# A change to a kernel

A Trainium2 kernel in Tile. Each change is traced through the code before it is run; then its result is given, and at the end why.

## The inputs

From the reference program:

~~~python
D_MODEL = 1024
BATCH = 1
SEQ = 256
DEPTH = 1
CHUNK = 64
Q_BLOCK = 128
MIX_WIDTH = D_MODEL
HG_WIDTH = MIX_WIDTH // 2
HG_HEADS = 4
HG_DK = HG_WIDTH // HG_HEADS
FOX_WIDTH = MIX_WIDTH - HG_WIDTH
FOX_HEADS = 8
FOX_DH = FOX_WIDTH // FOX_HEADS
IN_COLS = 4 * HG_WIDTH + 3 * FOX_WIDTH + FOX_HEADS
N_EXPERT_GROUPS = 4
EXPERTS_PER_GROUP = 4
N_EXPERTS = N_EXPERT_GROUPS * EXPERTS_PER_GROUP
TOP_K = 2
EXPERT_HIDDEN = D_MODEL // 2
NORM_EPS = 1e-6
NEG_INF = -1e30
DEPTH_2 = 2
RMS_EPS = 1e-6
D_FF = 2816
SSD_WIDTH = D_MODEL
SSD_HEADDIM = 64
SSD_HEADS = SSD_WIDTH // SSD_HEADDIM
SSD_GROUPS = 2
SSD_HPG = SSD_HEADS // SSD_GROUPS
SSD_STATE = 128
SSD_CONV = 5
SSD_CHUNK = 128
SSD_XBC = SSD_WIDTH + 2 * SSD_GROUPS * SSD_STATE
MLA_HEADS = 8
MLA_Q_LORA = D_MODEL // 4
MLA_KV_LORA = D_MODEL // 8
MLA_NOPE = 64
MLA_ROPE = 32
MLA_QK = MLA_NOPE + MLA_ROPE
MLA_V = 64
MLA_WIDTH = MLA_HEADS * MLA_V
ROPE_BASE = 10000.0
ATTN_BLOCK = 128
CONV_WIDTH = D_MODEL // 2
CONV_K = 3
def setup_inputs(seed=0):
    out = dict(first_inputs(seed))
    for name, value in second_inputs(seed + 1).items():
        if name != "x":
            out[name + "_2"] = value
    return out
def setup_inputs(seed=0):
    import zlib
    import numpy as np
    out = dict(_drawn_inputs(seed))
    spreads = {}
    factors = {'hg_norm': 2.831,
     'b_expert': 3.204,
     'mla_q_norm_2': 2.732,
     'mla_k_head_norm_2': 2.678,
     'b_group': 3.161}
    for name, (base, spread) in spreads.items():
        noise = np.random.default_rng([zlib.crc32(name.encode()), seed]).standard_normal(out[name].shape)
        drawn = base * np.exp(spread * noise) if base else spread * noise
        out[name] = __import__('jax').numpy.asarray(drawn.astype(out[name].dtype))
    for name, factor in factors.items():
        out[name] = (out[name] * factor).astype(out[name].dtype)
    return out
~~~

## The kernel

This version passes the check below. Parts that the changes do not touch are left out, as marked.

~~~python
import math
from contextlib import ExitStack
import numpy as np
import concourse.bacc as bacc
import concourse.bass as bass
import concourse.tile as tile
from concourse import bass_utils, mybir
F32 = mybir.dt.float32
F32R = mybir.dt.float32r
BF16 = mybir.dt.bfloat16
I32 = mybir.dt.int32
AF = mybir.ActivationFunctionType
OP = mybir.AluOpType
AX = mybir.AxisListType
PSUM = bass.MemoryType.PSUM
P = 128
T = 256
TB = 2
D = 1024
KT = 8
CH = 2048
EPS = 1e-6
DFF = 2816
NEG = -1e30
AHEAD = 300
URGENT = 500
# ... lines 27 to 33 stand in the diff
    a = w[:, c0:c0 + n * P].reshape(k, P, n, P)
    return [np.ascontiguousarray(a[:, :, i].transpose(1, 0, 2)).reshape(P, k * P) for i in range(n)]
def _agroup(w, c0, n, kper):
    k = w.shape[0] // P
    a = w[:, c0:c0 + n].reshape(k, P, n)
    return [np.ascontiguousarray(a[i:i + kper].transpose(1, 0, 2)).reshape(P, kper * n)
            for i in range(0, k, kper)]
def _stack(chunks):
    return np.ascontiguousarray(np.stack(chunks))
def _pairs(bt):
    return [np.concatenate(bt[i:i + 2], axis=1) for i in range(0, len(bt), 2)]
def _cols(v):
    v = np.asarray(v).reshape(-1)
    return v.reshape(-1, P).T
def _colstacked(parts):
    off, outs, pos = {}, [], 0
    for name, a in parts:
        off[name] = (pos, a.shape[1])
        outs.append(a)
        pos += a.shape[1]
    return off, np.ascontiguousarray(np.concatenate(outs, axis=1))
def layout(inp):
    f = {k: np.asarray(v) for k, v in inp.items()}
    out = {}
    out["x"] = np.ascontiguousarray(f["x"].reshape(TB, P, D))
    w = f["w_in"][0]
    out["win"] = _stack(
        _pairs(_btiles(w, 512, 4)) + _pairs(_btiles(w, 0, 4))
        + _agroup(w, 1024, 512, 4) + _agroup(w, 1536, 512, 4)
        + _pairs(_btiles(w, 2048, 4)) + _pairs(_btiles(w, 2560, 4)) + _agroup(w, 3072, 512, 4))
    out["wout"] = _stack(_agroup(f["w_out"][0], 0, 1024, 2))
    moe = []
    for e in range(16):
        moe += _agroup(f["w_gate"][0, e], 0, 512, 4) + _agroup(f["w_up"][0, e], 0, 512, 4)
        moe += _agroup(f["w_down"][0, e], 0, 1024, 2)
    out["wmoe"] = _stack(moe)
    for nm in ("ffn1", "ffn2"):
        for l in range(2):
            g, u, d = (f[f"{nm}_w_{s}_2"][l] for s in ("gate", "up", "down"))
            gt, ut = _btiles(g, 0, 22), _btiles(u, 0, 22)
            dn = _agroup(d, 0, 1024, 2)
            ch = []
            for i in range(11):
                for j in (2 * i, 2 * i + 1):
                    ch.append(np.concatenate([gt[j], ut[j]], axis=1))
                ch.append(dn[i])
            out[f"{nm}_{l}"] = _stack(ch)
    for l in range(2):
        w = f["w_in_2"][l]
        conv = _btiles(w, 3008, 12)
        ch, cc = conv[0:4], conv[8:12]
        cb = conv[4:8]
        order = []
        for i in range(4):
            order += [ch[i], cc[i], cb[i]]
        wl = np.concatenate([w[:, 2592:2592 + 416], w[:, 2560:2592]], axis=1)
        out[f"win2_{l}"] = _stack(_pairs(_btiles(w, 1024, 12)) + _pairs(order) + _pairs(_btiles(w, 0, 8)))
        out[f"wlat_{l}"] = _stack(_agroup(wl, 0, 448, 4))
        wo = f["w_out_2"][l]
        half = lambda a: _agroup(wo[a:a + 512], 0, 512, 4) + _agroup(wo[a:a + 512], 512, 512, 4)
        out[f"wout2_{l}"] = _stack(half(1536) + _agroup(wo[:1024], 0, 1024, 2) + half(1024))
        out[f"wuq_{l}"] = _agroup(f["mla_w_uq_2"][l], 0, 768, 2)[0]
        out[f"wukv_{l}"] = np.ascontiguousarray(f["mla_w_ukv_2"][l])
    cp = [("final", _cols(f["final_norm"])), ("attn_norm", _cols(f["attn_norm"])), ("ffn_norm", _cols(f["ffn_norm"])),
          ("lb0", _cols(f["hg_lb_logits"][0])), ("lb1", _cols(f["hg_lb_logits"][1])),
          ("hg_norm", _cols(f["hg_norm"])), ("fox_norm", _cols(np.tile(f["fox_norm"][0], 2))),
          ("foxf", np.concatenate(_agroup(f["w_in"][0], 3584, 8, 8), 0)),
          ("wr", _agroup(np.concatenate([f["w_group"][0], f["w_expert"][0]], axis=1), 0, 20, 8)[0]),
          ("fox_b", np.pad(f["fox_f_bias"][0].reshape(8, 1), ((0, 120), (0, 0))))]
    for l in range(2):
        cp += [(f"ffn1_norm{l}", _cols(f["ffn1_norm_2"][l])), (f"ffn2_norm{l}", _cols(f["ffn2_norm_2"][l])),
               (f"mix_norm{l}", _cols(f["mix_norm_2"][l])),
               (f"cw{l}", np.concatenate([_cols(f["ssd_conv_w_2"][l, j]) for j in range(5)], axis=1)),
               (f"cb{l}", _cols(f["ssd_conv_b_2"][l])),
               (f"dsk{l}", _cols(np.repeat(f["ssd_d_2"][l], 64))),
               (f"ssd_norm{l}", _cols(f["ssd_norm_2"][l])),
               (f"q_norm{l}", _cols(f["mla_q_norm_2"][l])), (f"kv_norm{l}", _cols(f["mla_kv_norm_2"][l])),
               (f"o_norm{l}", _cols(f["mla_out_norm_2"][l])),
               (f"vw{l}", np.concatenate([_cols(f["conv_w_2"][l, j]) for j in range(3)], axis=1)),
               (f"v_norm{l}", _cols(f["conv_out_norm_2"][l]))]
# ... lines 114 to 169 left out
class Kern:
    def __init__(self, tc, ctx, io):
        self.tc, self.nc, self.ctx, self.io = tc, tc.nc, ctx, io
# ... lines 173 to 177 left out
        self.wp = ep(name="wp", bufs=1)
# ... lines 179 to 184 left out
        with tc.high_priority(offset=100000):
            self.half_X(0)
            nc.scalar.dma_start(self.cf[:, :P], io["cf"][:, :P])
            nc.scalar.dma_start(self.colt[:, :24], io["cols"][:, :24])
        self.turn, self.nmore, self.slots, self.fine = 0, 0, [], False
# ... lines 190 to 192 left out
    def half_X(self, h):
        s = slice(h * 512, (h + 1) * 512)
        for t in range(TB):
            self.nc.sync.dma_start(self.X[t][:, s], self.io["x"][t][:, s])
    def small_inputs(self):
        nc, rows = self.nc, self.io["rows"]
        nc.sync.dma_start(self.colt[:, 24:], self.io["cols"][:, 24:])
        nc.sync.dma_start(self.cf[:, P:], self.io["cf"][:, P:])
# ... lines 201 to 215 left out
        with self.tc.high_priority(offset=AHEAD):
# ... lines 217 to 253 left out
        return self.tc.high_priority(offset=URGENT)
# ... lines 255 to 317 left out
    def ffn(self, w, final=False):
        with self.tc.tile_pool(name="ffn", bufs=1) as fp:
            self._ffn(fp, self.io[w], final)
    def final_norm(self, fp):
        nc, rows = self.nc, self.io["rows"]
# ... lines 323 to 331 left out
    def _ffn(self, fp, ap, final):
# ... lines 333 to 338 left out
        for part in range(2):
            self.projB(first[part][:, :T], w, part * 1024, xh, xl, 0, 4)
        self.enter(1)
        for part in range(2):
            self.projB(first[part][:, :T], w, part * 1024, xh, xl, 4, 8)
# ... lines 344 to 361 left out
        def gate_up(j):
            w = self.load(ap[3 * (j // 2) + j % 2])
            ps = self.bank()
            for part in range(2):
                self.projB(ps[:, part * T:(part + 1) * T], w, part * 1024, xh, xl)
# ... lines 367 to 398 left out
    def projA(self, w_ap, xh, xl, tag="wk", between=None):
        ps = [self.bank(tag) for _ in range(TB)]
        for c in range(2):
            w = self.load(w_ap[c])
            for k in range(4):
                kk = c * 4 + k
                for t in range(TB):
                    ts = slice(t * P, (t + 1) * P)
                    self.mm3(ps[t], xh[kk][:, ts], xl[kk][:, ts], *w(k * 512, 512), kk == 0, kk == KT - 1)
# ... lines 408 to 410 left out
    def _block1(self, mp):
        nc, io = self.nc, self.io
        win, wout = io["win"], io["wout"]
# ... lines 414 to 426 left out
        with self.tc.high_priority(offset=AHEAD):
            self.small_inputs()
            nc.sync.dma_start(lev, io["lev"])
# ... lines 430 to 473 left out
        H = dict(kT=kT, b=b, qT=qT, lev=lev, S=mp.tile([P, 4, TB, P], F32, name="S"),
# ... lines 475 to 522 left out
        self.slots = [s for h in range(2) for s in zip(*self.half_parts(h))]
# ... lines 524 to 534 left out
        self.head_norm(mp, o, 4, P, post=post)
# ... lines 536 to 596 left out
    def fox_cum(self, mp, xh, xl, invb):
# ... lines 598 to 604 left out
        for k in range(KT):
            s = slice(k * 8, (k + 1) * 8)
            self.mm3(ps[:8, :T], fh[:, s], fl[:, s], xh[k], xl[k], k == 0, k == KT - 1)
# ... lines 608 to 620 left out
        nc.vector.tensor_tensor_scan(cum, self.ones[:8].to_broadcast([8, T]), x, 0.0, op0=OP.mult, op1=OP.add)
    def values65(self, mp):
        v = mp.tile([P, TB, 8 * 65 + 31], F32, name="v65", tag="v65")
        self.nc.gpsimd.memset(v[:, :, 520:], 0.0)
        for t in range(TB):
            self.nc.gpsimd.memset(self.v65(v, t)[:, :, 64:65], 1.0)
        return v
    def v65(self, v, t):
        return v[:, t, 0:520].rearrange("p (h d) -> p h d", h=8)
    def fox_e(self, h, n):
        return self.esel[:, h:h + 1].to_broadcast([P, n])
    def fox_head(self, a, h):
        return a[64 * (h % 2):64 * (h % 2) + 64, h // 2]
    def fox_steps(self, mp, fq, fk, fv, cum, o):
        nc = self.nc
        e, hd = self.fox_e, self.fox_head
        units = [(1, 0, 0), (1, 1, 0), (1, 0, 2), (1, 1, 2), (0, 0, 0), (0, 1, 0)]
        st = {}
        def heads(u):
            t, par, j0 = units[u]
            return t, (t + 1) * P, [par + 2 * (j0 + j) for j in range(4 - 2 * t)]
        def logits(u):
            t, n, hs = heads(u)
            if u == 0:
                st["nh"] = self.split_rows(0, 8, cum[2], -1.0)
            ps = self.bank()
            for j, h in enumerate(hs):
                r = ps[:, j * n:(j + 1) * n]
                nc.tensor.matmul(r, hd(fq, h)[:, t * P:(t + 1) * P], hd(fk, h)[:, :n], start=True, stop=False)
                nc.tensor.matmul(r, e(h, P), st["nh"][:, :n], start=False, stop=False)
                nc.tensor.matmul(r[:, n - P:], self.identb, self.maskb[1], start=False, stop=True)
            p = st["p", u] = self.t512(mp, "p")
            self.softmax(mp, p, ps, len(hs), 1.0)
        def turn(u):
            p = st.pop(("p", u))
            ps = self.bank()
            for i in range(4):
                s = slice(i * P, (i + 1) * P)
                nc.tensor.transpose(ps[:, s], p[:, s], self.ident)
            pt = st["t", u] = self.t512(mp, "pt")
            self.evacuate(pt, ps, u % 2)
        def values(u):
            t, n, hs = heads(u)
            pt = st.pop(("t", u))
            ps = self.bank()
            nb = t + 1
            for j, h in enumerate(hs):
                for s in range(nb):
                    i = j * nb + s
                    nc.tensor.matmul(ps[:, j * 96:(j + 1) * 96], pt[:, i * P:(i + 1) * P],
                                     fv[:, s, h * 65:h * 65 + 96], start=s == 0, stop=s == nb - 1)
            pair = o[:, t].rearrange("p (a two) d -> p a two d", two=2)
            _, par, j0 = units[u]
            self.normalise_heads(mp, pair[:, j0:j0 + len(hs), par], ps, len(hs))
        return logits, turn, values
    def more_raw(self, n):
        self.morectx = self.tc.tile_pool(name="more", bufs=1)
        self.more, self.nmore = self.morectx.__enter__(), n
    def fewer_raw(self):
        self.morectx.__exit__(None, None, None)
        self.nmore = 0
    def raw(self, more=None):
        if more is None:
            self.turn = (self.turn + 1) % (NRAW + self.nmore)
            more = self.turn < self.nmore
        if more:
            return self.more.tile([P, CH], F32, name="more", tag="more", bufs=NMORE)
        return self.wp.tile([P, CH], F32, name="raw", tag="raw", bufs=NRAW)
    def moe(self):
        with self.tc.tile_pool(name="moe", bufs=1) as mp:
            self._moe(mp)
    def fetch(self, c, kind):
        ap = self.io["wmoe"][c]
        if kind != "p":
            t = self.raw(kind == "m")
            self.nc.sync.dma_start(t, ap)
            return lambda a, n: t[:, a:a + n]
        parts = []
        for i, tag in enumerate(("hi", "lo")):
            h = self.wp.tile([P, 1024], F32, name=f"whole{i}", tag=tag, bufs=5)
            self.nc.sync.dma_start(h, ap[:, i * 1024:(i + 1) * 1024])
            parts.append(h)
        return lambda a, n: parts[a // 1024][:, a % 1024:a % 1024 + n]
    def whole(self, c, p):
        if p:
            return self.fetch(c, "p")
        if c in self.early:
            return self.early.pop(c)
        last = c >= 84
        n, self.wturn = self.wturn, self.wturn + 1
        kinds = WHOLE.replace("p", "") if last else WHOLE
        with self.tc.high_priority(offset=AHEAD):
            return self.fetch(c, kinds[n % len(kinds)])
    def moe_chunks(self):
        for i in range(9):
            if i < 8:
                for part in range(2):
                    for c in range(2):
                        for j in range(2):
                            yield 6 * (2 * i + j) + 2 * part + c
            if i:
                for c in range(2):
                    for j in range(2):
                        yield 6 * (2 * i - 2 + j) + 4 + c
    def moe_enter(self, n, t):
        nc = self.nc
        if n == 0 and t == 0:
            self.xT = [self.blk.tile([P, 4, T], F32, name="xrt", tag="C", bufs=2) for _ in range(2)]
            self.xtok, self.rps = [], []
        if t == 0:
            self.xtok.append([self.act.tile([P, TB, 512], F32R, name=f"xt{p}{n}", tag=f"x{p}{n}") for p in "hl"])
        hi, lo = self.xtok[n]
        x = self.X[t][:, n * 512:(n + 1) * 512]
        last = n == 1 and t == 1
        def turn(n, t):
            ps = self.bank()
            for k in range(4):
                nc.tensor.transpose(ps[:, k * P:(k + 1) * P], self.X[t][:, (4 * n + k) * P:(4 * n + k + 1) * P], self.ident)
            self.evacuate(self.xT[n][:, :, t * P:(t + 1) * P], ps.rearrange("p (k t) -> p k t", k=4), n == t)
        def route(n, t):
            if n == 0:
                self.rps.append(self.bank())
            for k in range(4 * n, 4 * n + 4):
                nc.tensor.matmul(self.rps[t][:20, :P], self.wr[:, k], self.xT[n][:, k - 4 * n, t * P:(t + 1) * P],
                                 start=k == 0, stop=k == KT - 1)
        if n == 0 and t == 1:
            turn(0, 0)
        if n == 1 and t == 0:
            turn(0, 1)
            route(0, 0)
            route(0, 1)
        if last:
            turn(1, 0)
            route(1, 0)
            turn(1, 1)
            route(1, 1)
        with self.urgent():
            nc.scalar.copy(hi[:, t], x)
            if not last:
                nc.vector.tensor_tensor(lo[:, t], x, hi[:, t].bitcast(F32), op=OP.subtract)
        if last:
            nc.vector.tensor_tensor(lo[:, t], x, hi[:, t].bitcast(F32), op=OP.subtract)
    def _moe(self, mp):
        nc = self.nc
        self.early, self.wturn = {}, EARLY
        with self.tc.high_priority(offset=1500):
            for i, c in zip(range(EARLY), self.moe_chunks()):
                self.early[c] = self.fetch(c, WHOLE[i])
        with self.urgent():
            inv = self.inv_rms()
            R = self.route(mp, inv)
        first = self.moe_pass(mp, R, 0)
        next(first)
        R["gp"] = self.gates(mp, R)
        n = nc.values_load(R["big"][0:1, 0:1], min_val=0, max_val=T)
        self.more_passes(mp, R, n, 1)
# ... lines 777 to 783 stand in the diff
                pass
            self.more_passes(mp, R, n, p + 1)
    def first_max(self, mp, name, p, n):
        nc = self.nc
        m = mp.tile([P, n, 1], F32, name=name + "m")
        nc.vector.tensor_reduce(m[:, :, 0], p, axis=AX.X, op=OP.max)
        sc = mp.tile([P, n, 4], F32, name=name + "s")
        nc.vector.tensor_tensor(sc, p, m.to_broadcast([P, n, 4]), op=OP.is_equal)
        nc.vector.tensor_tensor(sc, sc, self.cfs("w4").unsqueeze(1).to_broadcast([P, n, 4]), op=OP.mult)
        ms = mp.tile([P, n, 1], F32, name=name + "k")
        nc.vector.tensor_reduce(ms[:, :, 0], sc, axis=AX.X, op=OP.max)
        oh = mp.tile([P, n, 4], F32, name=name + "o")
        nc.vector.tensor_tensor(oh, sc, ms.to_broadcast([P, n, 4]), op=OP.is_equal)
        return m, oh
    def route(self, mp, inv):
        nc = self.nc
        lt = mp.tile([20, T], F32, name="Lt")
        for t in range(TB):
            nc.vector.tensor_copy(lt[:, t * P:(t + 1) * P], self.rps[t][:20, :P])
        ps = self.bank()
        L = mp.tile([P, TB, 5, 4], F32, name="L")
        for t in range(TB):
            nc.tensor.transpose(ps[:, 20 * t:20 * t + 20], lt[:, t * P:(t + 1) * P], self.ident[:20, :20])
        for t in range(TB):
            nc.vector.scalar_tensor_tensor(L[:, t].rearrange("p g e -> p (g e)"), ps[:, 20 * t:20 * t + 20], inv[:, t:t + 1],
                                           self.row("br"), op0=OP.mult, op1=OP.add)
        m1, o1 = self.first_max(mp, "p1", L.rearrange("p t g e -> p (t g) e"), TB * 5)
        m1, o1 = (a.rearrange("p (t g) e -> p t g e", t=TB) for a in (m1, o1))
        e2 = mp.tile([P, TB, 4, 4], F32, name="rp2")
        for t in range(TB):
            nc.vector.scalar_tensor_tensor(e2[:, t], o1[:, t, 1:5], NEG, L[:, t, 1:5], op0=OP.mult, op1=OP.add)
        m2, o2 = self.first_max(mp, "p2", e2.rearrange("p t g e -> p (t g) e"), TB * 4)
        m2, o2 = (a.rearrange("p (t g) e -> p t g e", t=TB) for a in (m2, o2))
        sel = mp.tile([P, TB, 4, 4], F32, name="rsel")
        selb = mp.tile([P, TB, 16], BF16, name="rselb")
        oh = o1[:, :, 0].unsqueeze(3).to_broadcast([P, TB, 4, 4])
        nc.vector.tensor_tensor(sel, o1[:, :, 1:5], o2, op=OP.add)
        nc.vector.tensor_tensor(sel, sel, oh, op=OP.mult)
        nc.vector.tensor_copy(selb, sel.rearrange("p t g e -> p t (g e)"))
        cn = self.bank()
        for t in range(TB):
            r = cn[:, 16 * t:16 * t + 16]
            if t:
                nc.tensor.matmul(r, self.onesb, selb[:, 0], start=True, stop=False)
            nc.tensor.matmul(r, self.exclb, selb[:, t], start=t == 0, stop=True)
        for t in range(TB):
            nc.tensor.matmul(cn[:, 32:48], self.onesb, selb[:, t], start=t == 0, stop=t == 1)
        pos = mp.tile([P, TB, 16, 1], F32, name="rpos")
        nc.vector.scalar_tensor_tensor(pos.rearrange("p t e o -> p (t e o)"), cn[:, :32], 1.0,
                                       sel.rearrange("p t g e -> p (t g e)"), op0=OP.add, op1=OP.mult)
        big = mp.tile([P, 1], F32, name="rbig")
        nc.vector.tensor_reduce(big, cn[:, 32:48], axis=AX.X, op=OP.max)
        bigi = mp.tile([P, 1], I32, name="rbigi")
        nc.vector.tensor_copy(bigi, big)
        return dict(L=L, m1=m1, o1=o1, m2=m2, o2=o2, oh=oh, pos=pos, big=bigi, inv=inv)
    def gates(self, mp, R):
        nc = self.nc
        L, m1, o1, m2, o2 = (R[n] for n in ("L", "m1", "o1", "m2", "o2"))
        eg = mp.tile([P, TB, 4], F32, name="eg")
        pg = mp.tile([P, TB, 1], F32, name="pgs")
        nc.vector.tensor_tensor(eg, L[:, :, 0], m1[:, :, 0].to_broadcast([P, TB, 4]), op=OP.subtract)
        nc.scalar.activation(eg, eg, AF.Exp)
        nc.vector.tensor_reduce(pg[:, :, 0], eg, axis=AX.X, op=OP.add)
        r = mp.tile([P, TB, 4, 1], F32, name="rr")
        den = mp.tile([P, TB, 4], F32, name="rden")
        nc.vector.tensor_tensor(r, m2, m1[:, :, 1:5], op=OP.subtract)
        nc.scalar.activation(r, r, AF.Exp)
        for t in range(TB):
            nc.vector.tensor_scalar(den[:, t], r[:, t, :, 0], 1.0, pg[:, t], op0=OP.add, op1=OP.mult)
        nc.vector.reciprocal(den, den)
        iv = R["inv"].unsqueeze(2)
        nc.vector.tensor_tensor(den, den, iv.to_broadcast([P, TB, 4]), op=OP.mult)
        w = mp.tile([P, TB, 4, 4], F32, name="rw")
        for t in range(TB):
            nc.vector.tensor_tensor(w[:, t], o2[:, t], r[:, t].to_broadcast([P, 4, 4]), op=OP.mult)
        nc.vector.tensor_tensor(w, o1[:, :, 1:5], w, op=OP.add)
        nc.vector.tensor_tensor(w, w, R["oh"], op=OP.mult)
        gt = mp.tile([P, TB, 8, 3], F32, name="gate3")
        for t in range(TB):
            wt = w[:, t].rearrange("p g e -> p (g e)").rearrange("p (i j) -> p i j", j=2)
            nc.vector.tensor_tensor(w[:, t], w[:, t], den[:, t].unsqueeze(2).to_broadcast([P, 4, 4]), op=OP.mult)
            nc.vector.tensor_copy(gt[:, t, :, 0:2], wt)
            nc.vector.tensor_copy(gt[:, t, :, 2:3], R["inv"][:, t:t + 1].unsqueeze(1).to_broadcast([P, 8, 1]))
        gp = mp.tile([P, TB, 8, 2, 3], F32R, name="gatep")
        nc.scalar.copy(gp[:, :, :, 0], gt)
        nc.vector.tensor_tensor(gp[:, :, :, 1], gt, gp[:, :, :, 0].bitcast(F32), op=OP.subtract)
        return gp
    def moe_pass(self, mp, R, p):
        nc = self.nc
        pos = R["pos"]
        if p:
            pos = mp.tile([P, TB, 16, 1], F32, name="rpos2")
            nc.vector.tensor_scalar(pos, R["pos"], float(-SLOTS * p), None, op0=OP.add)
        groups = {}
        def start(g):
            G = groups[g] = dict(pm=mp.tile([P, TB, 4 * SLOTS], F32R, name="pm", bufs=2),
                                 x=mp.tile([P, KT, 4 * SLOTS], F32, name="xg", bufs=2), y=[])
            with self.urgent():
                for t in range(TB):
                    nc.vector.tensor_tensor(G["pm"][:, t].rearrange("p (e s) -> p e s", e=4),
                                            self.cfs("iota")[:, :SLOTS].unsqueeze(1).to_broadcast([P, 4, SLOTS]),
                                            pos[:, t, 4 * g:4 * g + 4].to_broadcast([P, 4, SLOTS]), op=OP.is_equal)
        def gather(g, k):
            pm, x = groups[g]["pm"], groups[g]["x"]
            ps = self.bank()
            for j in range(2):
                hi, lo = self.xtok[(k + j) // 4]
                s = slice((k + j) % 4 * P, ((k + j) % 4 + 1) * P)
                r = ps[:, j * T:(j + 1) * T]
                for t in range(TB):
                    nc.tensor.matmul(r, hi[:, t, s], pm[:, t], start=t == 0, stop=False)
                    nc.tensor.matmul(r, lo[:, t, s], pm[:, t], start=False, stop=t == 1)
            with self.urgent():
                nc.scalar.activation(x[:, k], ps[:, :T], AF.Copy, scale=self.col("ffn_norm", k))
                nc.vector.tensor_scalar(x[:, k + 1], ps[:, T:], self.col("ffn_norm", k + 1), None, op0=OP.mult)
        def slots(g):
            G = groups[g]
            G["pt"] = mp.tile([P, 2, T], F32R, name="pT", bufs=2)
            ps = self.bank()
            for i in range(2):
                for t in range(TB):
                    nc.tensor.matmul(ps[:, 6 * i:6 * i + 6], G["pm"][:, t, i * P:(i + 1) * P],
                                     R["gp"][:, t, 2 * g + i].rearrange("p a b -> p (a b)"), start=t == 0, stop=t == 1)
            gv = mp.tile([P, 2, 2, 3], F32, name="gsv", bufs=2)
            nc.vector.tensor_copy(gv.rearrange("p i a b -> p (i a b)"), ps[:, :12])
            for j in range(2):
                h = slice(64 * j, 64 * j + 64)
                nc.vector.tensor_tensor(gs[h, 2 * g:2 * g + 2, 0:1], gv[h, :, 0, j:j + 1], gv[h, :, 1, j:j + 1], op=OP.add)
            nc.vector.tensor_tensor(gs[:, 2 * g:2 * g + 2, 1:2], gv[:, :, 0, 2:3], gv[:, :, 1, 2:3], op=OP.add)
            ps = self.bank()
            for i in range(2):
                for t in range(TB):
                    nc.tensor.transpose(ps[:, i * T + t * P:i * T + (t + 1) * P],
                                        G["pm"][:, t, i * P:(i + 1) * P].bitcast(F32), self.ident)
            nc.scalar.copy(G["pt"].rearrange("p i t -> p (i t)"), ps)
        def two(out, x, c, wt, a, first, last):
            for j in range(2):
                h = slice(64 * j, 64 * j + 64)
                nc.tensor.matmul(out[h], x[:, c + 64 * j:c + 64 * j + 64], wt[j](a, 512), start=first, stop=last)
        def half(i, part, between=None):
            x = groups[i // 2]["x"]
            ps = self.bank()
            for c in range(2):
                wt = [self.whole(6 * (2 * i + j) + 2 * part + c, p) for j in range(2)]
                for k in range(4):
                    if between is not None and k % 2 == 0:
                        between(4 * c + k)
                    two(ps, x[:, 4 * c + k], i % 2 * P, wt, k * 512, c == 0 and k == 0, c == 1 and k == 3)
            return ps
        def hidden(i, gate, up):
            sg = mp.tile([P, 512], F32, name="msg", bufs=1)
            h = mp.tile([P, 512], F32, name="mh", bufs=2)
            with self.urgent():
                nc.scalar.activation(sg, gate, AF.Silu, scale=gs[:, i, 1:2])
                nc.vector.scalar_tensor_tensor(h, up, gs[:, i, 0:1], sg, op0=OP.mult, op1=OP.mult)
            return h
        def hidden_T(h):
            ps = self.bank()
            for k in range(4):
                nc.tensor.transpose(ps[:, k * P:(k + 1) * P], h[:, k * P:(k + 1) * P], self.ident)
            ht = mp.tile([P, 512], F32, name="mht", bufs=2)
            with self.urgent():
                nc.scalar.copy(ht, ps)
            return ht
        def down(i, ht):
            G, acc = groups[i // 2], [self.bank("acc") for _ in range(2)]
            wt = [None, None]
            for n, c in ((0, 0), (0, 1), (1, 0), (1, 1)) if i == 7 and not p else ((0, 0), (1, 0), (0, 1), (1, 1)):
                if wt[c] is None:
                    wt[c] = [self.whole(6 * (2 * i + j) + 4 + c, p) for j in range(2)]
                for k in range(2):
                    two(acc[n], ht, (2 * c + k) * P, wt[c], k * 1024 + n * 512, c == 0 and k == 0, c == 1 and k == 1)
                if c == 1:
                    yh, yl = (mp.tile([P, 512], F32R, name=f"y{a}{i % 2}{n}") for a in "hl")
                    with self.urgent():
                        nc.scalar.copy(yh, acc[n])
                        nc.vector.tensor_sub(yl, acc[n], yh.bitcast(F32))
                    G["y"].append((n, i % 2, yh, yl))
        def place(g, n):
            G = groups[g]
            y = [a for a in G["y"] if a[0] == n]
            for t in range(TB):
                ps = self.bank()
                for q, (_, i, yh, yl) in enumerate(y):
                    sl = G["pt"][:, i, t * P:(t + 1) * P]
                    nc.tensor.matmul(ps, sl, yh, start=q == 0, stop=False)
                    nc.tensor.matmul(ps, sl, yl, start=False, stop=q == 1)
                self.add_to_X(t, n, ps, 1.0)
        def begin(g):
            start(g)
            for k in range(0, KT, 2):
                gather(g, k)
        begin(0)
        yield
        gs = mp.tile([P, 8, 2], F32, name="gslot")
        h = None
        for i in range(9):
            if i < 8:
                if p and i and i % 2 == 0:
                    begin(i // 2)
                gate = half(i, 0)
            if i:
                ht = hidden_T(h)
            if i >= 3 and i % 2 == 1 and i < 8:
                for n in range(2):
                    place(i // 2 - 1, n)
            if i < 8:
                if i % 2 == 0:
                    slots(i // 2)
                ahead = i % 2 and i < 7 and not p
                if ahead:
                    start(i // 2 + 1)
                up = half(i, 1, (lambda k: gather(i // 2 + 1, k)) if ahead else None)
                h = hidden(i, gate, up)
            if i:
                down(i - 1, ht)
        for n in range(2):
            place(3, n)
    def setup(self):
        nc, c = self.nc, self.const
        self.ones = c.tile([P, 1], F32, name="ones")
        nc.vector.memset(self.ones, 1.0)
        self.esel = c.tile([P, 16], F32R, name="esel")
        nc.vector.tensor_copy(self.esel, self.cfs("esel"))
        self.identb = c.tile([P, P], BF16, name="identb")
        nc.vector.tensor_copy(self.identb, self.ident)
        self.onesb = c.tile([P, P], BF16, name="onesb")
        nc.vector.memset(self.onesb, 1.0)
        self.exclb = c.tile([P, P], BF16, name="exclb")
        nc.vector.tensor_copy(self.exclb, self.cfs("excl"))
        self.fin = c.tile([P, KT], F32, name="fin")
        nc.vector.tensor_tensor(self.fin, self.col("final"), self.col("ffn1_norm0"), op=OP.mult)
        self.wr = c.tile([P, KT, 20], F32, name="wr")
        nc.vector.tensor_tensor(self.wr, self.col("wr").rearrange("p (k e) -> p k e", k=KT),
                                self.col("ffn_norm").unsqueeze(2).to_broadcast([P, KT, 20]), op=OP.mult)
        self.maskb = []
        for nm in ("low", "excl"):
            m = c.tile([P, P], BF16, name=f"mask_{nm}")
            nc.vector.tensor_scalar(m, self.cfs(nm), NEG, None, op0=OP.mult)
            self.maskb.append(m)
        self.rows48 = [self.zero_row(c, 0)]
    def zero_row(self, pool, i):
        z = pool.tile([P, T], F32R, name=f"rows{i}")
        self.nc.vector.tensor_scalar(z, self.ones.to_broadcast([P, T]), 0.0, None, op0=OP.mult)
        return z
    def split_rows(self, i, n, src, scale=1.0):
        nc = self.nc
        z = self.rows48[i]
        nc.scalar.activation(z[:n], src, AF.Copy, scale=scale)
        nc.vector.scalar_tensor_tensor(z[32:32 + n], src, scale, z[:n].bitcast(F32), op0=OP.mult, op1=OP.subtract)
        return z
    def mix_tables(self):
        nc = self.nc
# ... lines 1037 to 1041 left out
        nc.scalar.dma_start(posi, self.io["pos"])
# ... lines 1043 to 1065 left out
    def projB(self, out, w, off, xh, xl, k0=0, k1=KT):
        for k in range(k0, k1):
            self.mm3(out, *w(off + k * P, P), xh[k], xl[k], k == 0, k == KT - 1)
# ... lines 1069 to 1077 left out
        return mp.tile([P, T], F32, name=name, tag="t256", bufs=6)
    def t512(self, mp, name):
        return mp.tile([P, 512], F32, name=name, tag="t512", bufs=self.n512)
# ... lines 1081 to 1084 left out
    def _mix(self, l, mp):
        nc, io = self.nc, self.io
        win, wlat, wout = io[f"win2_{l}"], io[f"wlat_{l}"], io[f"wout2_{l}"]
# ... lines 1088 to 1090 left out
        for c in range(2):
            w = self.load(wlat[c], 4 * 448, 896)
            for k in range(4):
                for t in range(TB):
                    ts = slice(t * P, (t + 1) * P)
                    kk = c * 4 + k
                    self.mm3(lps[t][:, :448], xh[kk][:, ts], xl[kk][:, ts], *w(k * 448, 448), kk == 0, kk == KT - 1)
# ... lines 1098 to 1120 left out
        cv = dict(y=mp.tile([P, 4, T], F32, name="cvy"), pp=pp, at={}, invb2=invb2, invb=invb, ops=[])
# ... lines 1122 to 1201 left out
                nc.vector.tensor_tensor(pp[:, 1:T + 1], o, cv["at"][i], op=OP.mult)
# ... lines 1203 to 1211 left out
                nc.vector.tensor_tensor(y, o, cv["at"][i], op=OP.mult)
# ... lines 1213 to 1247 left out
        return (mp.tile([P, T], F32R, name="oh", tag="oh", bufs=4), mp.tile([P, T], F32R, name="ol", tag="ol", bufs=4))
    def out_tile(self, acc, wt, i, hh, hl, first, last, tail=None):
        for h in range(2):
            for t in range(TB):
                ts = slice(t * P, (t + 1) * P)
                self.mm3(acc[t][h], hh[:, ts], hl[:, ts], *wt(i * 1024 + h * 512, 512), first, last)
                if tail is not None:
                    tail(h, t)
    def out_proj(self, acc, w, c0, ops, first, last, tail=None):
        n = len(ops)
        for j in range(0, n, 2):
            wt = self.load(w[c0 + j // 2])
            if tail is not None and j == n - 2:
                for h in range(2):
                    for t in range(TB):
                        for i in range(2):
                            hh, hl = (a[:, t * P:(t + 1) * P] for a in ops[j + i])
                            self.mm3(acc[t][h], hh, hl, *wt(i * 1024 + h * 512, 512), False, i == 1)
                        tail(h, t)
                return
            for i in range(2):
                self.out_tile(acc, wt, i, *ops[j + i], first and j + i == 0, last and j + i == n - 1)
    def ssd_prepare(self, l, mp, lat):
# ... lines 1271 to 1273 left out
        raw, ab, dt, ld, nd = mk("dtraw"), mk("dtab"), mk("dt"), mk("dtln"), mk("dtna")
# ... lines 1275 to 1280 left out
        nc.vector.scalar_tensor_tensor(dt, raw, 0.0, ab, op0=OP.max, op1=OP.add)
# ... lines 1282 to 1307 left out
        return dict(tgt=tgt, src=src, u=u, tx=tx)
# ... lines 1309 to 1332 left out
    def ssd_scan(self, l, mp, S, xs, zs, wout, mla, cv):
# ... lines 1334 to 1337 left out
        slots = [s for h in range(2) for s in zip(*self.half_parts(h))]
# ... lines 1339 to 1395 left out
        def project(i, hh, hl):
# ... lines 1397 to 1399 left out
            if i % 2 == 0:
                S["wt"] = self.load(wout[2 + i // 2], eng=nc.gpsimd)
            if i % 4 < 3:
                self.out_tile(S["acc"], S["wt"], i % 2, hh, hl, i % 4 == 0, False)
# ... lines 1404 to 1408 left out
            self.out_tile(S["acc"], S["wt"], 1, hh, hl, False, True,
                          lambda n, t: self.add_to_X(t, n, S["acc"][t][n], inv[:, g, t:t + 1]))
        def project_others(c, ops, n, tag):
            wt = self.load(wout[c + n], eng=nc.gpsimd)
            for t in range(TB):
# ... lines 1414 to 1416 left out
                for i in range(4):
                    hh, hl = (a[:, t * P:(t + 1) * P] for a in ops[i])
                    self.mm3(ps, hh, hl, *wt(i * 512, 512), i == 0, i == 3)
# ... lines 1420 to 1446 left out
    def mla_latent(self, mp, lat):
# ... lines 1448 to 1460 left out
        return dict(lat=lat, ss=ss)
    def mla_project(self, l, mp, M):
        nc, io = self.nc, self.io
# ... lines 1464 to 1479 left out
        w = self.load(io[f"wuq_{l}"], 1536, 768)
# ... lines 1481 to 1491 left out
        w = self.load(io[f"wukv_{l}"], 1024)
# ... lines 1493 to 1592 left out
    def head_norm(self, mp, o, nh, dh, ts=(0, 1), post=None):
# ... lines 1594 to 1639 left out
def body(tc, io, out, phases):
    with ExitStack() as ctx:
        k = Kern(tc, ctx, io)
# ... lines 1643 to 1648 left out
def build(arrs, phases=PHASES):
    nc = bacc.Bacc("TRN2", target_bir_lowering=False, num_devices=1, dynamic_dma_scratch_size=1024)
    io = {n: nc.dram_tensor(f"in_{n}_dram", a.shape, mybir.dt.from_np(a.dtype), kind="ExternalInput").ap()
          for n, a in arrs.items()}
    out = nc.dram_tensor("out_0_dram", (T, D), F32, kind="ExternalOutput").ap()
    with tile.TileContext(nc) as tc:
        body(tc, io, out, phases)
# ... lines 1656 to 1661 left out
~~~

## The check

Each version is built for the chip and then run in the instruction-level simulator with its race detector on. The run must end, and the outputs must be finite and agree with the reference within bounds. A version can fail by a data race, a semaphore race, a deadlock, NaN or inf, wrong values, a read of memory that it has not written, or a refusal by the build. The simulator fills memory that was never written with NaN and refuses most reads of bytes that still belong to an earlier tile. Tile gives a tile its slot at its first write; tiles of one tag take their slots in the order in which the code first writes them, while other ready work may be reordered; a deadlock over slots is found when the kernel is built.

## Change 1, to the kernel above

~~~diff
--- before.py
+++ after.py
@@ -27,7 +27,7 @@
 NRAW = 3
 NMORE = 7
 WHOLE = "mmmmrrrmmmppppp"
-EARLY = 13
+EARLY = 0
 SLOTS = 64
 def _btiles(w, c0, n):
     k = w.shape[0] // P
@@ -777,7 +777,7 @@
         for _ in first:
             pass
     def more_passes(self, mp, R, n, p):
-        if True:
+        if p * SLOTS >= T:
             return
         with self.tc.If(n > p * SLOTS, preferred_fallthrough_block=False):
             for _ in self.moe_pass(mp, R, p):
~~~

### Trace

1. Hunk 1 sets `EARLY` from 13 to 0. It touches the `early` dictionary, `wturn`, and the time at which the `more`, `raw`, `hi` and `lo` slots are first taken. Hunk 2 turns `if True: return` into `if p * SLOTS >= T: return`. It touches three nested `tc.If` bodies, the new `rpos2` tile, and reuse of the tags `pm`, `xg`, `pT`, `gsv`, `gslot`, `mh`, `mht`, `y*`, `hi` and `lo`.

2. With `EARLY = 0`, `zip(range(EARLY), self.moe_chunks())` yields nothing, so `early` is empty and `wturn` is 0. `whole(c, 0)` misses `if c in self.early` and fetches with `kinds[n % len(kinds)]`. `WHOLE` has 15 letters: 4 m, 3 r, 3 m, 5 p. Calls 0 to 12 give mmmmrrrmmmppp and call 13 gives p, the same kinds that `WHOLE[i]` gave before. For i=0, `half` asks for chunks 0, 6, 1, 7, then 2, 8, 3, 9, which is the order of `moe_chunks`. Chunks c >= 84 use a 10-letter list indexed by the same n as before. No weight chunk changes identity.

3. Can the late fetch starve for slots? `half` holds two chunks per c; `down` holds at most four. The tags have 7 `more`, 3 `raw` and 5 `hi`/`lo` slots, and a run of four holds at most four p or three r. Every tile is read right after its fetch, so slots return.

4. Recursion: p=1 has 64 < 256, p=2 has 128, p=3 has 192, and p=4 gives 256 >= 256 and returns. Three nested bodies are built. `n` comes from `R["big"]`, int32, written by `tensor_copy(bigi, big)` on all 128 partitions from the ones-matrix count, so `[0:1, 0:1]` is written.

5. The call stands after `next(first)` and before `for _ in first`. Pass 0 has therefore done `begin(0)` and its `pm` and `xg` stay live across all three bodies. Both tags have `bufs=2`. Does pass 1 need a third slot? Its `begin(0)` takes the second. `begin(1)` comes at i=2 through `if p and i and i % 2 == 0`. By then `slots(0)`, the last reader of that `pm`, ran at i=0, and `half(1, 1)`, the last reader of that `xg`, ran at i=1. The second slot is free from the pool while pass 0 keeps the first. Groups 2 and 3, at i=4 and i=6, repeat this. `ahead` is false for p > 0, so no early `start` occurs.

6. `hi`/`lo` in pass 1: `down` loads `wt[0]` and `wt[1]`, four of each tag, against 5 slots. Old early items 10 to 12 would have held three p chunks across the body, leaving two; with `EARLY = 0` none is held. The two hunks fit together here.

7. `pT`: pass 0 has not reached `slots`. In pass 1, g=0's `pT` lives until `place(0)` at i=3 and g=1's is taken at i=2: two live, two slots. `y*` has one slot per name: `down(0)` at i=1, `down(1)` at i=2, `place(0)` at i=3 before `down(2)`. `gslot` of pass 0 is allocated after its yield, hence after the bodies. The `mh`/`mht` chain is that of pass 0. `rpos2` is read up to `start(3)`, and pass 2 writes it later.

8. Are results altered if a body runs? `R["pos"] - 64p` picks positions 64p+1 onward if the iota starts at 1; `(count + 1) * sel` suggests so, though the table's line is left out. Unselected entries become negative and match nothing. Gathers read `self.xtok`, not X, so pass 1's `add_to_X` does not disturb pass 0's later gathers. `R["gp"]` is written before the call. If no body runs, pass 0 does the same sums as before; the previous version passed with 64 slots alone, so n is evidently no more than 64 for that input, or the excess was within bounds.

9. Operands: `tensor_scalar` for `rpos2` is fp32 SBUF to SBUF on VectorE. The `two` halves write partitions 0:64 and 64:128 of one bank; the Trainium skill's PSUM page makes zero regions per bank and quadrant, so their starts do not clear each other. DMAs in the body issue from sync into `hi`/`lo`. `rpos2` adds 2*16*4 = 128 bytes per partition. The bodies of `add_to_X` and `bank` are left out.

10. Weighing: the riskiest new access is the `pm`/`xg` allocation inside the bodies while pass 0 holds one slot. It closes on `if p and i and i % 2 == 0: begin(i // 2)`, with `hi`/`lo` closed by the empty `early`. The remaining doubt is the builder's handling of three nested blocks and the small space growth. The forecast is a pass.

Verdict before the run: it passes the check (chance of passing: 84 in 100).

### Result

The version deadlocked.

~~~text
DeadlockException: Deadlock detected!
Tile more_5878 (needed by I-5879, InstDMACopy from kernel.py::696) is waiting for a slot of tag 'more' (without tag= or offset=, a tile's tag is its name) of pool 'more' (bufs=7); all of that tag's slots are held by more_5725, more_5727, more_5737, more_5739, more_5781, more_5796, more_5798.
Tile raw_5930 (needed by I-5931, InstDMACopy from kernel.py::696) is waiting for a slot of tag 'raw' (without tag= or offset=, a tile's tag is its name) of pool 'wp' (bufs=3); all of that tag's slots are held by raw_5767, raw_5769, raw_5779.
Tile pm_1790 (needed by I-1787, BassTileConditionalBlock from kernel.py::782) is waiting for a slot of tag 'pm' (without tag= or offset=, a tile's tag is its name) of pool 'moe' (bufs=2); only 1 of that tag's slots is held (by pm_1697), but this control-flow block can't start until as many are free as its body uses.
If the tiles on a line above must be live at the same time, raise bufs= for their tag or give some of them another tag.
  line 1659, in kernel: nc = build(arrs)
  line 1654, in build: with tile.TileContext(nc) as tc:
~~~

## Trying a fix

The block of `kernel.py::782`, the first `tc.If`, cannot start: its body uses both slots of tag `pm` (`bufs=2`), and `pm_1697` holds one. That tile is pass 0's group 0: `next(first)` runs `begin(0)`, and its last readers, in `slots(0)`, come only in `for _ in first`, after `more_passes`. Step 5 let the body manage with the one free slot, but slots are demanded before entry. `xg`, with the same two slots and life, stands likewise. The seven `more` and three `raw` holders fit pass 0's first ten fetches, whose readers likely queue behind the block. The line replacing `if True:` built the block; `EARLY` is not the cause. Pass 0 must hold no slot of the body's tags at entry. Finishing it first supplies that; extra `pm` and `xg` slots would cost space.

~~~diff
--- before.py
+++ after.py
@@ -774,7 +774,7 @@
         R["gp"] = self.gates(mp, R)
         n = nc.values_load(R["big"][0:1, 0:1], min_val=0, max_val=T)
-        self.more_passes(mp, R, n, 1)
         for _ in first:
             pass
+        self.more_passes(mp, R, n, 1)
     def more_passes(self, mp, R, n, p):
         if p * SLOTS >= T:
~~~

Pass 0 now reads its last `pm`, `xg`, `pT`, `gslot`, `y*` and `hi`/`lo` before the block is reached in slot order, so every tag of the body can become free. No slot is added. Gathers read `self.xtok`, so the order of the additions to X changes only rounding. Risks are the nested blocks' own demands, a PSUM or weight slot held by left-out code, and state in the unprinted `add_to_X`. A pass is likely. Chance of passing: 82 in 100.

The patched version passed the check.

The run confirms that the block can be built once pass 0 ends before it; it does not show that a body ran, and the version was not run on a chip. For the check, the patch cures the fault; in the code, all of pass 0's weights are now fetched and read ahead of the block. "the same two slots and life" is wrong: `half(1, 1)` reads `xg` last. The message names only `pm`; that `xg` stands in the way too is inferred from the code. "must hold no slot" overstates: enough free slots would do. "likely" marks the readers as a guess.

## Why change 1 failed

The deciding rule is the message's own: a control-flow block starts only when each tag has as many slots free as the tiles begun in its body use, so it did not help that the body could have reused one `pm` slot in turn. A tile begun before the block, not used in its body and last read after it is subtracted. Before the change `if True: return` kept the block from being built, so two slots were enough for pass 0 alone.

On a chip. The build stops while the instructions are being ordered, so no program exists and nothing reaches a chip.

The trace in hindsight. Step 5 went wrong. It found the right tiles, then counted "The second slot is free from the pool while pass 0 keeps the first", as if the body took slots one by one like straight-line code. Step 10 repeated the error by closing on `begin(i // 2)`; it left "the builder's handling of three nested blocks" as residual doubt, but did not name the entry condition.

Step 3 is also false in "Every tile is read right after its fetch". `whole` fetches under `self.tc.high_priority(offset=AHEAD)`, and the message shows all `more` and `raw` slots full while further fetches wait. Step 6 rightly saw that no early fetch holds a `hi`/`lo` slot, but that said nothing of `pm`. The patched version keeps `EARLY = 0`, so no run tested that hunk alone.

To carry over. When a change makes a Tile conditional block live, list every tag its body uses and compare the slots that the tiles begun in it use with those free at entry. A tile taken before the block, not used in its body and last read after it is subtracted, even if the body itself would reuse one slot in turn.
